# A change to a kernel

A Trainium2 kernel in raw Bass. Each change is traced through the code before it is run; then its result is given, and at the end why.

## The inputs

From the reference program:

~~~python
D_MODEL = 1024
BATCH = 1
SEQ = 512
DEPTH = 1
N_META = 16
ATTN_HEADS = 8
ATTN_HEAD_DIM = 64
ATTN_WIDTH = ATTN_HEADS * ATTN_HEAD_DIM
IDX_HEADS = 8
IDX_HEAD_DIM = 64
IDX_SCALE = (IDX_HEADS ** -0.5) * (IDX_HEAD_DIM ** -0.5)
ATTN_SCALE = ATTN_HEAD_DIM ** -0.5
TOPK_MAX = 256
Q_BLOCK = 128
HGRN_HEADS = 4
HGRN_KEY_DIM = 128
HGRN_VAL_DIM = 128
HGRN_WIDTH = HGRN_HEADS * HGRN_VAL_DIM
CHUNK = 64
MIX_WIDTH = ATTN_WIDTH + HGRN_WIDTH
IN_WIDTH = 4 * ATTN_WIDTH + IDX_HEADS * IDX_HEAD_DIM + IDX_HEAD_DIM + IDX_HEADS + 4 * HGRN_WIDTH
ROPE_THETA = 500000.0
ROPE_FRACTION = 4
EPS = 1e-6
kernel_name = "hymba_dsa_hgrn2_hybrid"
_drawn_inputs = setup_inputs
def setup_inputs(seed: int = 0) -> dict:
    key = jax.random.key(seed)
    ks = jax.random.split(key, 12)
    f32 = jnp.float32
    return {
        "x": jax.random.normal(ks[0], (BATCH, SEQ, D_MODEL), f32),
        "meta_tokens": jax.random.normal(ks[1], (N_META, D_MODEL), f32),
        "mix_norm": 1.0 + 0.05 * jax.random.normal(ks[2], (DEPTH, D_MODEL), f32),
        "w_in": jax.random.normal(ks[3], (DEPTH, D_MODEL, IN_WIDTH), f32) * D_MODEL ** -0.5,
        "idx_k_norm_g": 1.0 + 0.05 * jax.random.normal(ks[4], (DEPTH, IDX_HEAD_DIM), f32),
        "idx_k_norm_b": 0.02 * jax.random.normal(ks[5], (DEPTH, IDX_HEAD_DIM), f32),
        "attn_out_norm": 1.0 + 0.05 * jax.random.normal(ks[6], (DEPTH, ATTN_WIDTH), f32),
        "hgrn_lb_logits": 0.5 * jax.random.normal(ks[7], (DEPTH + 1, HGRN_WIDTH), f32),
        "hgrn_out_norm": 1.0 + 0.05 * jax.random.normal(ks[8], (DEPTH, HGRN_VAL_DIM), f32),
        "w_out": jax.random.normal(ks[9], (DEPTH, MIX_WIDTH, D_MODEL), f32) * MIX_WIDTH ** -0.5,
        "final_norm": 1.0 + 0.05 * jax.random.normal(ks[10], (D_MODEL,), f32),
    }
def setup_inputs(seed=0):
    import zlib
    import numpy as np
    out = dict(_drawn_inputs(seed))
    spreads = {}
    factors = {'attn_out_norm': 3.068, 'hgrn_lb_logits': 2.737, 'hgrn_out_norm': 2.949}
    for name, (base, spread) in spreads.items():
        noise = np.random.default_rng([zlib.crc32(name.encode()), seed]).standard_normal(out[name].shape)
        drawn = base * np.exp(spread * noise) if base else spread * noise
        out[name] = __import__('jax').numpy.asarray(drawn.astype(out[name].dtype))
    for name, factor in factors.items():
        out[name] = (out[name] * factor).astype(out[name].dtype)
    return out
~~~

## The kernel

This version passes the check below. Parts that the changes do not touch are left out, as marked.

~~~python
from contextlib import ExitStack
import numpy as np
import concourse.bass as bass
from concourse import mybir
ACT = mybir.ActivationFunctionType
ALU = mybir.AluOpType
AX = mybir.AxisListType
F32 = mybir.dt.float32
F32R = mybir.dt.float32r
U8 = mybir.dt.uint8
P = 128
SEQ, D, NMETA = 512, 1024, 16
HEADS, HD = 8, 64
AW = HEADS * HD
GH, GK = 4, 128
TILES = SEQ // P
META = TILES
KC = D // P
QUARTERS = 4
KQ = KC // QUARTERS
TOPK = min(256, SEQ // 4)
RAW, RING, PROBS = 3, 6, 4
LEVELS = 7
TOP_OPS = 9
LAG = 5
INF_LEVEL = LEVELS
EPS = 1e-6
ATTN_SCALE = HD ** -0.5
IDX_SCALE = (8 ** -0.5) * (64 ** -0.5)
NEG = -1.0e30
TAKEN = -3.0e38
IKW = 72
GROUPS = {
# ... lines 34 to 46 left out
ORDER = list(GROUPS)
def row_chunk(g, k):
    return (k + KC // 2) % KC if g in ("o0", "o1") else k
def level_tables():
    u, p = np.meshgrid(np.arange(P), np.arange(P), indexing="ij")
# ... lines 52 to 58 left out
    after = (u > p).astype(np.float32)
# ... lines 60 to 65 left out
    pieces = [s == t] + [level == l for l in (4, 3, 2, 1, 0)]
    kept = np.stack(pieces, 1).astype(np.float32)
    return sums, after, kept
PIECES = 7
BLOCKS = [(0, 64, 64, 128), (0, 32, 32, 64), (64, 96, 96, 128)]
def rope_tables():
    half = HD // 4 // 2
    inv = np.float32(500000.0) ** (-np.arange(half, dtype=np.float32) * np.float32(2.0) / np.float32(2 * half))
    pos = np.zeros((P, TILES + 1), np.float32)
    for t in range(TILES):
        pos[:, t] = NMETA + t * P + np.arange(P)
    pos[:NMETA, META] = np.arange(NMETA)
    ang = (pos[:, :, None] * inv.astype(np.float32)).astype(np.float32)
    cos, sin = np.cos(ang.astype(np.float64)), np.sin(ang.astype(np.float64))
    return (np.concatenate([cos, cos], 2).astype(np.float32), np.concatenate([-sin, sin], 2).astype(np.float32))
def schedule():
    s = []
    def proj(g, i):
        s.append(("proj", g, GROUPS[g][2][i]))
    def weights(g, *qs):
        s.extend(("weights", g, q) for q in qs)
    def group(g, between=None):
        units = GROUPS[g][2]
        nxt = ORDER[ORDER.index(g) + 1] if g != ORDER[-1] else None
        between, last = between or {}, len(s)
        for i in range(len(units)):
            if nxt:
                weights(nxt, *[q for q in range(2) if i == max(0, min(q + 1, len(units) - 2))])
            if i == len(units) - 1 and nxt:
                n = len(s) - last
                s.insert(last + (n * 2 // 3 if i else n), ("weights", nxt, 2))
                s.append(("weights", nxt, 3))
            proj(g, i)
            last = len(s)
            s.extend(between.get(i, []))
    def gates(t, hp, levels):
        return [("gate", t, hp, l) for l in levels]
    def turn(t, hp):
        last = (t, hp) == (TILES - 1, 1)
        nt, nhp = (t, 1) if hp == 0 else (t + 1, 0)
        out = [("piece", t, hp, 0)]
        if hp == 1 and not last:
            out += [("kT", nt)]
        out += [("piece", t, hp, 1), ("piece", t, hp, 2)]
        if hp == 0 and t:
            out += [("state", t - 1)]
        out += gates(t, hp, [3, 2, 1, 0, INF_LEVEL])
        if last:
            return out + [("piece", t, hp, j) for j in range(3, PIECES)] + [("out", t), ("mixH", t)]
        if hp == 1:
            out += [("suffix", t)]
        out += [("decay", nt, nhp, 1)]
        for j in range(3, PIECES):
            out += [("piece", t, hp, j)]
            if j < PIECES - 1:
                out += gates(nt, nhp, [LEVELS + 2 - j])
        out += [("decay", nt, nhp, 0)]
        if hp == 0 and t:
            out += [("mixH", t - 1)]
        if hp == 1:
            out += [("out", t)]
        return out
    def index(b):
        return [("index", b, h) for h in range(8)]
    def attend(first, last):
        out = []
        for n in range(first, last):
            b, h = divmod(n, HEADS)
            if b < TILES:
                out.append(("probT", b, h))
            ahead, ah = divmod(n + 3, HEADS)
            if ahead < TILES:
                if ah == 0:
                    out.append(("meta", ahead))
                out.append(("score", ahead, ah))
                if ah == HEADS - 1:
                    out.append(("pmeta", ahead))
            if n:
                pb, ph = divmod(n - 1, HEADS)
                if pb < TILES:
                    out.append(("pv", pb, ph))
                if ph == HEADS - 3:
                    out.append(("metaT", pb))
                if ph == HEADS - 1:
                    out.append(("attn", pb))
                if ph == 1 and pb:
                    out.append(("mixA", pb - 1))
                if ph == 2 and pb:
                    out.append(("mixT", pb - 1, 0))
        return out
    rounds = [(kind, r, b) for r in range(TOPK // 8) for kind in ("find", "take") for b in range(1, TILES)]
    def top(n, steps=()):
        out, steps, n = [], list(steps), min(n, len(rounds))
        for i in range(n):
            out.append(rounds.pop(0))
            out += steps[len(steps) * i // n:len(steps) * (i + 1) // n]
        return out + (steps if n == 0 else [])
    s += [("norm", 0), ("hT", 0, 0)]
    weights("hf", 0)
    s += [("hT", 0, 1), ("norm", 1)]
    weights("hf", 1, 2)
    s += [("hT", 1, 0), ("hT", 1, 1), ("norm", 2)]
    weights("hf", 3)
    s += [("floor", 0)]
    group("hf", {0: [("hT", 2, 0), ("hT", 2, 1), ("norm", 3), ("floor", 1)],
                 1: [("hT", 3, 0), ("hT", 3, 1), ("norm", META), ("gate f", 0)],
                 2: [("gate f", 1), ("hT", META, 0), ("hT", META, 1)], 3: [("gate f", 2), ("gate f", 3)],
                 4: [("gate f", META)]})
    group("ikw", {0: [("ikT",)]})
    logs = [("log", t) for t in GROUPS["hf"][2]]
    group("iq", {0: [logs[0], ("kiT",), ("ropeT", "iq", 1)],
                 1: [logs[1], ("ropeT", "iq", 2)] + index(1),
                 2: [logs[2], ("ropeT", "iq", 3)] + index(2)[0:4]})
    T = TOP_OPS
    group("hi", {0: [logs[3]] + index(2)[4:], 1: [logs[4]] + index(3)[0:4], 2: index(3)[4:], 3: top(T), 4: top(T)})
    group("hq", {0: top(T, [("suffix", META), ("kT", 0)]), 1: top(T, [("state", META)]),
                 2: top(T, [("decay", 0, 0, 1), ("decay", 0, 0, 0)]),
                 3: top(T, gates(0, 0, [6, 5, 4]))})
    group("hg", {0: turn(0, 0), 1: turn(0, 1), 2: turn(1, 0), 3: turn(1, 1)})
    group("ag", {0: turn(2, 0), 1: turn(2, 1), 2: turn(3, 0), 3: turn(3, 1)})
    group("ak", {0: top(T) + [("ropeT", "ak", META)], 1: top(T) + [("ropeT", "ak", 0)],
                 2: top(T) + [("ropeT", "ak", 1)], 3: top(T) + [("ropeT", "ak", 2)], 4: top(96)})
    group("aq", {0: [("biases",), ("ropeT", "ak", 3)], 1: [("ropeT", "aq", 0)], 2: [("ropeT", "aq", 1)], 3: [("ropeT", "aq", 2)]})
    group("av", {0: [("ropeT", "aq", 3), ("meta", 0), ("score", 0, 0), ("score", 0, 1), ("score", 0, 2)],
                 1: attend(0, 7), 2: attend(7, 13) + [("mixT", 0, 1)],
                 3: attend(13, 18) + [("mixT", 1, 1)], 4: [("mixT", 2, 1)] + attend(18, 22)})
    group("o0", {0: [("mixT", 3, 1)] + attend(22, 26), 1: attend(26, 30),
                 2: attend(30, 33) + [("mixA", 3), ("mixT", 3, 0)]})
    group("o1", {1: [("final", 0)], 2: [("final", 1)], 3: [("final", 2), ("final", 3)]})
    return s
SCHEDULE = schedule()
FILL = {"meta": 4, "kiT": 8, "ropeT": 2, "out": 2, "decay": 0.5, "state": 1, "index": 1, "score": 1,
        "probT": 1, "pv": 1, "metaT": 1, "attn": 1, "mixT": 1, "ikT": 1, "suffix": 1,
        "pieces": (0.6, 0.6, 1.2, 1, 1, 1.3, 1.3)}
def fill_before(step, part):
    if step[0] == "piece":
        return FILL["pieces"][step[3]]
    return FILL.get(step[0], 0)
def tensor_order():
    order, between = [], []
    for step in SCHEDULE:
        if step[0] == "proj":
            _, g, t = step
            needs = {}
            for i, (s, _) in enumerate(between):
                if s[0] == "hT" and (s[1] == t or g in ("hq", "ikw")) or g in ("o0", "o1") and s == ("mixT", t, 1):
                    needs[0] = i + 1
                if g in ("o0", "o1") and s == ("mixT", t, 0):
                    needs[KC // 2] = min(i + 1 + LAG, len(between))
            first = needs.get(0, 0)
            order += between[:first]
            between = between[first:]
            want = np.cumsum([fill_before(*s) for s in between])
            done = 0
            for k in range(KC):
                while k and done < needs.get(k, 0) - first:
                    order.append(between[done])
                    done += 1
                order.append((step, k))
                while done < len(between) and (k == KC - 1 or want[done] * (KC - 1) <= (k + 1) * want[-1]):
                    order.append(between[done])
                    done += 1
            between = []
        else:
            between.append((step, None))
    early = [(("proj", "o1", 0), k) for k in range(KC // 2)]
    order = [o for o in order if o not in early]
    wait = order.index((("mixT", TILES - 1, 0), None))
    return order[:wait] + early + order[wait:] + between
TENSOR_ORDER = tensor_order()
class Order:
    def __init__(self, keys):
        self.keys = list(keys)
        self.n = {k: i for i, k in enumerate(self.keys)}
        assert len(self.n) == len(self.keys), [k for k in self.keys if self.keys.count(k) > 1][:5]
    def at(self, key):
        return self.n[key] + 1
class Banks:
    def __init__(self, full, free, turns):
        self.full, self.free = full, free
        self.order = Order([k for k, _ in turns])
        self.bank = dict(turns)
        seen = {}
        self.turn = {}
        for k, b in turns:
            self.turn[k] = seen.get(b, 0)
            seen[b] = self.turn[k] + 1
    def wait_free(self, eng, key):
        if self.turn[key]:
            eng.wait_ge(self.free[self.bank[key]], self.turn[key])
    def wait_full(self, eng, key):
        eng.wait_ge(self.full, self.order.at(key))
    def wait_freed(self, eng, key):
        eng.wait_ge(self.free[self.bank[key]], self.turn[key] + 1)
    def freed(self, key):
        return self.free[self.bank[key]]
def units():
    return [s[1:] for s in SCHEDULE if s[0] == "proj"]
def hymba_layer(nc, x, meta_tokens, mix_norm, w_in, idx_g, idx_b, attn_g, lb_logits, hgrn_g, w_out,
                final_g, t_ident, t_cos, t_sin, t_sums, t_after, t_kept, t_causal, out):
    with ExitStack() as ctx:
        def sb(name, shape, dt=F32, where=ctx):
            return where.enter_context(nc.sbuf_tensor(name, shape, dt))
        def sem(name):
            return ctx.enter_context(nc.semaphore(name))
# ... lines 271 to 279 left out
        after = sb("after", [P, P], F32R)
        kept = sb("kept", [P, PIECES - 1, P], U8)
# ... lines 282 to 316 left out
        with ExitStack() as r2:
# ... lines 318 to 322 left out
            E = sb("E", [P, LEVELS + 1, 2, P], where=r2)
            q_inf = sb("q_inf", [P, GH, P], where=r2)
            A = sb("A", [P, GH, P], where=r2)
            S = sb("S", [P, GH, GK], where=r2)
            hkT = sb("hkT", [P, GH, P], where=r2)
            k_end = sb("k_end", [P, 512], where=r2)
        with ExitStack() as r2:
            kT = sb("kT", [P, 4, SEQ], where=r2)
            kmT = sb("kmT", [P, 4, 2 * NMETA], where=r2)
            V = sb("V", [P, TILES, 512], where=r2)
# ... lines 333 to 346 left out
        bank = [ctx.enter_context(nc.psum_tensor(f"bank{i}", [P, 512], F32)) for i in range(8)]
# ... lines 348 to 379 left out
        def of(*kinds):
            return [s for s in SCHEDULE if s[0] in kinds]
        pj = Banks(full["pj"], free["pj"], [(u, i % 2) for i, u in enumerate(units())])
        tr_keys = of("hT", "kT", "ikT", "kiT", "ropeT", "probT", "metaT", "mixT")
        tr = Banks(full["tr"], free["tr"], [(k, 2 + i % 2) for i, k in enumerate(tr_keys)])
# ... lines 385 to 401 left out
        mi = Banks(full["mi"], free["mi"], mi_turns)
        quarters = Order([s[1:] for s in of("weights")])
        def lo_on_pool(n):
            g, q = quarters.keys[n]
            return q == 1 if g == "hf" else q % 2 == 0 if g in ("ikw", "iq") else True
# ... lines 407 to 409 left out
        def wait_lo(eng, key):
            if key in lo_pool.n:
                eng.wait_ge(s_wlo_pool, lo_pool.at(key))
            else:
                eng.wait_ge(s_wlo_dve, lo_dve.at(key))
        def wait_slot_used(eng, n):
            if n >= RING:
                g, q = quarters.keys[n - RING]
                if q == QUARTERS - 1:
                    pj.wait_full(eng, (g, GROUPS[g][2][-1]))
                else:
                    eng.wait_ge(s_wused, used.at((g, q)))
# ... lines 422 to 444 left out
        def rows_of(t):
            return NMETA if t == META else P
        def cols_of(t):
            return slice(SEQ, SEQ + NMETA) if t == META else slice(t * P, (t + 1) * P)
        def temp_of(u):
            return temp[0:(rows_of(u[1]) if u[0] == "hf" else P), temps.n[u] % 2, :]
        def f_of(t):
            if t == META:
                return k_end[0:NMETA, :]
            return E[:, :, :, :].rearrange("p l h t -> p (l h t)")[:, t * 512:(t + 1) * 512]
        def wait_temp(eng, u):
            n = temps.n[u]
            if n < 2:
                return
            old = temps.keys[n - 2]
            if old[0] == "hf":
                eng.wait_ge(s_fk, hfs.at(old[1]))
            else:
                pj.wait_freed(eng, old)
        def heads_of(ap, n=HEADS):
            return ap.rearrange("p (h d) -> p h d", h=n)
        block = ctx.enter_context(nc.Block())
        @block.sync
        def _(sp):
            def load_x(t):
                r = rows_of(t)
                n = norms.n[t]
                if n >= 3:
                    tr.wait_full(sp, ("hT", norms.keys[n - 3], 1))
                src = meta_tokens if t == META else x[0, t * P:(t + 1) * P, :]
                sp.dma_start(x_t[0:r, n % 3, :], src).then_inc(s_xin[t], 16)
            def load_w(n):
                g, q = quarters.keys[n]
                c0, width, _ = GROUPS[g]
                w = w_out[0] if g in ("o0", "o1") else w_in[0]
                k0 = row_chunk(g, q * KQ)
                src = w[k0 * P:(k0 + KQ) * P, c0:c0 + width]
                if n >= RAW:
                    wait_lo(sp, quarters.keys[n - RAW])
                sp.dma_start(w_raw[:, n % RAW, :, 0:width], src.rearrange("(k p) c -> p k c", p=P))\
                    .then_inc(s_raw[n % RAW], 16)
            def load_tables():
                sp.dma_start(staged[:, 0:1024], t_sums).then_inc(s_staged, 16)
                sp.dma_start(staged[:, 1024:1152], t_after).then_inc(s_staged, 16)
                sp.dma_start(staged[:, 1152:1152 + 6 * P], t_kept.rearrange("p j t -> p (j t)")).then_inc(s_staged, 16)
                sp.dma_start(cos[:], t_cos).then_inc(s_rot, 16)
                sp.dma_start(sin[:], t_sin).then_inc(s_rot, 16)
                sp.dma_start(bias[0][:], t_causal).then_inc(s_causal, 16)
# ... lines 493 to 505 left out
            for n in range(5, len(quarters.keys)):
                load_w(n)
                if quarters.keys[n] == ("o0", 0):
                    pj.wait_freed(sp, ("av", META))
                    sp.wait_ge(s_vzero, 2)
                    for h in range(HEADS):
                        sp.dma_start(V_meta[h * NMETA:(h + 1) * NMETA, h * HD:(h + 1) * HD],
                                     v_row[:, h * HD:(h + 1) * HD]).then_inc(s_vm, 16)
                    sp.dma_start(fb[:], final_g.rearrange("(o c) -> o c", o=1).broadcast_to([P, D])).then_inc(s_fb, 16)
                if quarters.keys[n] == ("hg", 1):
                    sp.wait_ge(s_acc, rels.at((3, 7)))
                    sp.dma_start(gain_a[:], attn_g[0:1, :].broadcast_to([P, 512])).then_inc(s_gains, 16)
                    sp.dma_start(gain_h[:], hgrn_g[0:1, :].broadcast_to([P, GK])).then_inc(s_gains, 16)
                if quarters.keys[n] == ("ikw", 3):
                    tr.wait_full(sp, ("hT", META, 1))
                    sp.dma_start(idx_gb[:, 0, :], idx_g[0:1, :].broadcast_to([P, 64])).then_inc(s_idxg, 16)
                    sp.dma_start(idx_gb[:, 1, :], idx_b[0:1, :].broadcast_to([P, 64])).then_inc(s_idxg, 16)
                if quarters.keys[n] == ("o0", 3):
                    sp.wait_ge(s_mixH, 4)
# ... lines 525 to 531 left out
        def _(pool):
            steps = [0]
            def link(ins):
                steps[0] += 1
                ins.then_inc(s_p, 1)
                pool.wait_ge(s_p, steps[0])
            def rstd(dst, src, scale, done, r=P, eps=EPS):
                link(pool.tensor_scalar(dst, src, scale, eps, ALU.mult, ALU.add))
                pool.tensor_tensor(dst, dst, mhalf[0:r, 0:dst.shape[1]], ALU.pow).then_inc(done, 1)
            link(pool.memset(mhalf, -0.5))
            pool.memset(A[:, :, :], 0.0).then_inc(s_azero, 1)
            for step in SCHEDULE:
# ... lines 544 to 579 left out
                elif kind == "proj" and step[1:] == ("ak", META):
                    sd.wait_full(pool, ("decay", 3, 1, 0, 1))
                    pool.memset(kmT[:, :, :], 0.0).then_inc(s_vzero, 1)
                    tr.wait_full(pool, ("kT", 3))
                    pool.wait_ge(s_X, gates.at((3, 1, INF_LEVEL)))
                    pool.wait_ge(s_kend, suffixes.at(2))
# ... lines 586 to 595 left out
        def _(act):
            steps = [0]
            def link(ins):
                steps[0] += 1
                ins.then_inc(s_a, 1)
                act.wait_ge(s_a, steps[0])
            act.dma_start(gb[:], mix_norm[0:1, :].broadcast_to([P, D])).then_inc(s_gb, 16)
            act.dma_start(ident[:], t_ident).then_inc(s_ident, 16)
            def weights_hi(g, q):
                n = quarters.n[(g, q)]
                width = GROUPS[g][1]
                wait_slot_used(act, n)
                act.wait_ge(s_raw[n % RAW], 16 * (n // RAW + 1))
                ins = act.activation(w_hi[:, n % RING, :, 0:width], w_raw[:, n % RAW, :, 0:width], ACT.Copy)
                ins.then_inc(s_whi, 1)
            def unit(g, t):
# ... lines 612 to 616 left out
                if g in ("hf", "hq", "hg", "ag"):
                    wait_temp(act, u)
                    pj.wait_full(act, u)
                    ins = act.activation(temp_of(u), src[0:r, :], ACT.Tanh, scale=0.5)
                    ins.then_inc(pj.freed(u) if g == "hf" else s_tanh, 1)
                elif g == "hi":
                    pj.wait_full(act, u)
                    act.activation(hv[0:r, t, :], src[0:r, :], ACT.Copy).then_inc(pj.freed(u), 1)
                elif g == "av":
                    pj.wait_full(act, u)
                    act.wait_ge(s_mixH, 4)
                    dst = v_row[:, :] if t == META else V[:, t, :]
                    act.activation(dst, src[0:r, :], ACT.Copy).then_inc(pj.freed(u), 1)
                elif g == "ikw":
                    pj.wait_full(act, u)
                    act.activation(ikT[0:IKW, :], src[0:IKW, :], ACT.Copy).then_inc(pj.freed(u), 1)
                else:
                    n = ropes.n[u]
                    if n >= 2:
                        tr.wait_full(act, ("ropeT",) + ropes.keys[n - 2])
                    pj.wait_full(act, u)
                    act.activation(rows[0:r, n % 2, :], src[0:r, :], ACT.Copy).then_inc(pj.freed(u), 1)
            for step in SCHEDULE:
                kind = step[0]
# ... lines 641 to 651 left out
                elif kind == "hT":
# ... lines 653 to 656 left out
                    act.activation(hT_hi[:, 4 * half:4 * half + 4, cols_of(t)],
                                   b[:, :].rearrange("p (k t) -> p k t", k=4)[:, :, 0:r], ACT.Copy).then_inc(s_hhi, 1)
                elif kind == "weights":
                    weights_hi(*step[1:])
                elif kind == "proj":
                    unit(*step[1:])
                elif kind == "log":
                    t = step[1]
                    r = rows_of(t)
                    if hfs.n[t] == 0:
                        act.wait_ge(s_staged, 48)
                        act.activation(sums[:, :, :].rearrange("p l t -> p (l t)"), staged[:, 0:1024], ACT.Copy)
                        act.activation(after[:], staged[:, 1024:1152], ACT.Copy)
                    act.wait_ge(s_fk, hfs.at(t))
                    link(act.activation(f_of(t), f_of(t), ACT.Ln))
                    act.activation(g_hi[0:r, t, :], f_of(t), ACT.Copy).then_inc(s_ghi, 1)
                elif kind == "ikT":
                    tr.wait_full(act, step)
                    act.activation(ik_row[:, :, :], bank[tr.bank[step]][:, 0:TILES * IKW]
                                   .rearrange("p (t c) -> p t c", t=TILES), ACT.Copy).then_inc(tr.freed(step), 1)
                elif kind == "kiT":
                    tr.wait_full(act, step)
                    act.activation(kiT[:, :], bank[tr.bank[step]][:, :], ACT.Copy).then_inc(tr.freed(step), 1)
                elif kind == "ropeT":
                    _, g, t = step
                    b4 = bank[tr.bank[step]][:, :].rearrange("p (j t) -> p j t", j=4)
                    tr.wait_full(act, step)
                    if g == "iq":
                        ins = act.activation(qiT[:, :, (t - 1) * P:t * P], b4, ACT.Copy)
                    elif g == "aq":
                        ins = act.activation(qT[:, :, t * P:(t + 1) * P], b4, ACT.Copy)
                    elif t == META:
                        act.wait_ge(s_vzero, 2)
                        act.activation(kmT[0:HD, :, 0:NMETA], b4[0:HD, :, 0:NMETA], ACT.Copy)
                        ins = act.activation(kmT[HD:P, :, NMETA:2 * NMETA], b4[HD:P, :, 0:NMETA], ACT.Copy)
                    else:
                        ins = act.activation(kT[:, :, t * P:(t + 1) * P], b4, ACT.Copy)
                    ins.then_inc(tr.freed(step), 1)
                elif kind == "index":
                    _, b, h = step
                    n = rels.n[(b, h)]
                    if n >= 2:
                        act.wait_ge(s_acc, n - 1)
                    sd.wait_full(act, step)
                    w = (b + 1) * P
                    act.activation(rel[:, n % 2, 0:w], bank[sd.bank[step]][:, 0:w], ACT.Relu)\
                        .then_inc(sd.freed(step), 1)
                elif kind == "kT":
                    t = step[1]
                    tr.wait_full(act, step)
                    if kTs.n[t]:
                        mi.wait_full(act, ("piece", t - 1, 1, 0))
                        act.wait_ge(s_X, gates.at((t - 1, 1, INF_LEVEL)))
                    act.activation(hkT[:, :, :], bank[tr.bank[step]][:, :].rearrange("p (h t) -> p h t", h=GH),
                                   ACT.Copy).then_inc(tr.freed(step), 1)
                elif kind == "decay":
                    _, t, hp, half = step
                    n = pairs.n[(t, hp)]
                    if n:
                        mi.wait_full(act, ("piece",) + pairs.keys[n - 1] + (2 if half else PIECES - 1,))
                        act.wait_ge(s_X, gates.at(pairs.keys[n - 1] + (INF_LEVEL,)))
                    for i in range(2):
                        key = step + (i,)
                        sd.wait_full(act, key)
                        act.activation(E[:, 4 * half:4 * half + 4, i, :],
                                       bank[sd.bank[key]][:, :].rearrange("p (l t) -> p l t", l=4), ACT.Exp)\
                            .then_inc(sd.freed(key), 1)
                elif kind == "suffix":
                    t = step[1]
                    r = rows_of(t)
                    mi.wait_full(act, step)
                    if suffixes.n[t]:
                        mi.wait_full(act, ("state", suffixes.keys[suffixes.n[t] - 1]))
                    act.activation(k_end[0:r, :], bank[6][0:r, :], ACT.Exp).then_inc(mi.freed(step), 1)
                elif kind == "out":
                    t = step[1]
                    mi.wait_full(act, step)
                    if outs.n[t]:
                        act.wait_ge(s_mixH, mixHs.at(outs.keys[outs.n[t] - 1]))
                    act.activation(o_row[:, :], bank[7][:, :], ACT.Copy, scale=0.5).then_inc(mi.freed(step), 1)
                    mi.wait_freed(act, step)
                    for h in range(GH):
                        link(act.activation(junk[:, :], o_row[:, h * GK:(h + 1) * GK], ACT.Square,
                                            accum_out=ms_h[:, h:h + 1])) if h < GH - 1 else \
                            act.activation(junk[:, :], o_row[:, h * GK:(h + 1) * GK], ACT.Square,
                                           accum_out=ms_h[:, h:h + 1]).then_inc(s_osq, 1)
                elif kind == "meta":
                    b = step[1]
                    mi.wait_full(act, step)
                    if b >= 2:
                        tr.wait_full(act, ("metaT", b - 2))
                    else:
                        act.wait_ge(s_mixH, 4)
                    act.activation(pm[:, b % 2, :], bank[6][:, 0:P], ACT.Copy).then_inc(mi.freed(step), 1)
                elif kind == "pmeta":
                    act.wait_ge(s_pmsub, pmetas.at(step[1]))
                    half = pm[:, step[1] % 2, :]
                    act.activation(half, half, ACT.Exp, scale=ATTN_SCALE).then_inc(s_pmexp, 1)
                elif kind == "score":
                    _, b, h = step
# ... lines 757 to 760 left out
                elif kind == "probT":
# ... lines 762 to 765 left out
                    if n >= 2:
                        act.wait_ge(s_pv, n - 1)
                    act.activation(probT[:, n % 2, 0:w], bank[tr.bank[step]][:, 0:w], ACT.Copy)\
                        .then_inc(tr.freed(step), 1)
                elif kind == "metaT":
                    tr.wait_full(act, step)
                    if step[1]:
                        mi.wait_full(act, ("attn", step[1] - 1))
                    act.activation(pmT[:, :], bank[tr.bank[step]][:, 0:P], ACT.Copy).then_inc(tr.freed(step), 1)
                elif kind == "attn":
                    mi.wait_freed(act, step)
                    act.activation(attn_squares, attn_row, ACT.Square, accum_out=ms_a).then_inc(s_asq, 1)
                elif kind == "mixT":
                    _, t, half = step
                    tr.wait_full(act, step)
                    act.activation(hT_hi[:, 4 * half:4 * half + 4, cols_of(t)],
                                   bank[tr.bank[step]][:, :].rearrange("p (k t) -> p k t", k=4), ACT.Copy)\
                        .then_inc(s_mhi, 1)
                elif kind == "final":
# ... lines 785 to 791 left out
        def _(dve):
            steps = [0]
            def mark(ins):
                steps[0] += 1
                ins.then_inc(s_v, 1)
                return steps[0]
            def link(ins):
                dve.wait_ge(s_v, mark(ins))
            def over_heads(ap, n=HEADS, d=HD):
                return ap.rearrange("p (h o) -> p h o", o=1).broadcast_to([P, n, d])
            def rope(rot, rot_swapped, c, sn, tmp):
                mark(dve.tensor_tensor(tmp, rot_swapped, sn, ALU.mult))
                dve.wait_ge(s_v, steps[0])
                link(dve.tensor_tensor(rot, rot, c, ALU.mult))
                return dve.tensor_tensor(rot, rot, tmp, ALU.add)
            def silu(u, dst):
                z = temp_of(u)
                dve.wait_ge(s_tanh, silus.at(u))
                dve.scalar_tensor_tensor(out=dst, in0=z, scalar=1.0, in1=bank[pj.bank[u]][:, :], op0=ALU.add,
                                         op1=ALU.mult).then_inc(pj.freed(u), 1)
            last_round = {}
            for step in SCHEDULE:
# ... lines 814 to 835 left out
                elif kind == "hT" or kind == "mixT":
# ... lines 837 to 843 left out
                    dve.tensor_tensor(hT_lo[at], bank[tr.bank[step]][:, :].rearrange("p (k t) -> p k t", k=4)[:, :, 0:r],
                                      hT_hi[at].bitcast(F32), ALU.subtract).then_inc(tr.freed(step), 1)
                elif kind == "weights" and step[1:] in lo_dve.n:
                    g, q = step[1:]
# ... lines 848 to 855 left out
                elif kind == "proj":
# ... lines 857 to 875 left out
                    elif g in ("o0", "o1"):
# ... lines 877 to 880 left out
                        yt = y[:, t, half * 512:(half + 1) * 512]
                        dve.tensor_tensor(yt, yt, bank[pj.bank[u]][:, :], ALU.add).then_inc(pj.freed(u), 1)
                elif kind == "gate f":
                    t = step[1]
                    r = rows_of(t)
                    z = temp_of(("hf", t))
                    pj.wait_freed(dve, ("hf", t))
                    link(dve.tensor_tensor(z, z, half_span[0:r, :], ALU.mult))
                    link(dve.tensor_tensor(f_of(t), z, middle[0:r, :], ALU.add))
                    dve.tensor_scalar(hk[0:r, t, :], f_of(t), -1.0, 1.0, ALU.mult, ALU.add).then_inc(s_fk, 1)
                elif kind == "ikT":
# ... lines 892 to 906 left out
                    dve.wait_ge(s_idxg, 32)
                    gain = idx_gb[:, 0:1, :].broadcast_to(per_tile)
                    shift = idx_gb[:, 1:2, :].broadcast_to(per_tile)
                    link(dve.tensor_tensor(two, two, over_heads(ik_rs, TILES, 64), ALU.mult))
                    link(dve.tensor_tensor(two, two, gain, ALU.mult))
# ... lines 912 to 934 left out
                elif kind == "find":
                    b = step[2]
                    dve.wait_ge(s_v, last_round[b])
                    last_round[b] = mark(dve.max(top8[:, b, :], bias[b][:, :]))
                elif kind == "take":
                    b = step[2]
                    dve.wait_ge(s_v, last_round[b])
                    last_round[b] = mark(dve.match_replace(bias[b][:, :], top8[:, b, :], bias[b][:, :], TAKEN))
                elif kind == "biases":
                    for b in range(1, TILES):
                        dve.wait_ge(s_v, last_round[b])
                        last_round[b] = mark(dve.tensor_scalar(bias[b][:, :], bias[b][:, :], 0.5 * TAKEN, NEG,
                                                               ALU.is_gt, ALU.mult))
                elif kind == "gate":
                    _, t, hp, l = step
                    for i in range(2):
                        sd.wait_freed(dve, ("decay", t, hp, int(l >= 4), i))
                    tr.wait_freed(dve, ("kT", t))
                    pair = slice(2 * hp, 2 * hp + 2)
                    keys, queries = hkT[:, pair, :], hqT[:, pair, t * P:(t + 1) * P]
                    if l == INF_LEVEL:
                        if hp == 0 and t:
                            mi.wait_full(dve, ("out", t - 1))
                        dve.tensor_copy(decay_end[:, t % 2, pair], E[:, INF_LEVEL, :, P - 1])
                        dve.tensor_tensor(q_inf[:, pair, :], E[:, INF_LEVEL, :, :], queries, ALU.mult).then_inc(s_X, 1)
                    else:
                        def halves(ap):
                            return ap.rearrange("p h (b two m) -> p h b two m", two=2, m=1 << l)
                        e = halves(E[:, l, :, :])
                        for side, z in ((0, keys), (1, queries)):
                            ins = dve.tensor_tensor(e[:, :, :, side, :], e[:, :, :, side, :],
                                                    halves(z)[:, :, :, side, :], ALU.mult)
                        ins.then_inc(s_X, 1)
                elif kind == "piece":
                    _, t, hp, j = step
                    pair = slice(2 * hp, 2 * hp + 2)
                    if (t, hp, j) == (0, 0, 0):
                        dve.wait_ge(s_azero, 1)
                        dve.wait_ge(s_kept, 1)
                    if j == 0 and hp == 0 and t:
                        mi.wait_full(dve, ("out", t - 1))
                    src = bank[mi.bank[step]][:, 0:2 * P].rearrange("p (h t) -> p h t", h=2)
                    mi.wait_full(dve, step)
                    if j:
                        mi.wait_freed(dve, ("piece", t, hp, j - 1))
                    if j == 1:
                        for s0, s1, t0, t1 in BLOCKS:
                            ins = dve.tensor_copy(A[s0:s1, pair, t0:t1], src[s0:s1, :, t0:t1])
                    else:
                        ins = dve.copy_predicated(A[:, pair, :], kept[:, max(j - 1, 0):max(j, 1), :].broadcast_to([P, 2, P]), src)
                    ins.then_inc(mi.freed(step), 1)
                elif kind == "suffix":
                    t = step[1]
                    r = rows_of(t)
                    mi.wait_freed(dve, step)
                    dve.tensor_tensor(k_end[0:r, :], k_end[0:r, :], hk[0:r, t, :], ALU.mult).then_inc(s_kend, 1)
                elif kind == "state":
                    t = step[1]
                    mi.wait_full(dve, step)
                    if t == META:
                        dve.tensor_copy(S[:, :, :], bank[6][:, :].rearrange("p (h v) -> p h v", h=GH))\
                            .then_inc(mi.freed(step), 1)
                    else:
                        mi.wait_full(dve, ("out", t))
                        for h in range(GH):
                            ins = dve.scalar_tensor_tensor(out=S[:, h, :], in0=S[:, h, :],
                                                           scalar=decay_end[:, t % 2, h:h + 1],
                                                           in1=bank[6][:, h * GK:(h + 1) * GK],
                                                           op0=ALU.mult, op1=ALU.add)
                        ins.then_inc(mi.freed(step), 1)
                elif kind == "mixH":
                    t = step[1]
                    dve.wait_ge(s_ors, mixHs.at(t))
                    o4 = o_row[:, :].rearrange("p (h v) -> p h v", h=GH)
                    link(dve.tensor_tensor(o4, o4, over_heads(rs_h, GH, GK), ALU.mult))
                    dve.wait_ge(s_gate, t + 1)
                    dve.scalar_tensor_tensor(out=mixH[:, t, :], in0=mixH[:, t, :], scalar=0.5, in1=o_row[:, :],
                                             op0=ALU.mult, op1=ALU.mult).then_inc(s_mixH, 1)
                elif kind == "meta":
                    b = step[1]
                    mi.wait_freed(dve, step)
                    link(dve.tensor_reduce(mmax[b % 2], pm[:, b % 2, :].rearrange("p (h m) -> p h m", h=HEADS), AX.X, ALU.max))
                elif kind == "score":
                    _, b, h = step
# ... lines 1019 to 1022 left out
                    dve.tensor_tensor_reduce(prob[:, h % PROBS, 0:w], bank[sd.bank[step]][:, 0:w], bias[b][:, :], 1.0,
                                             mmax[b % 2][:, h:h + 1], ALU.add, ALU.max, pmax[b % 2][:, h:h + 1])\
                        .then_inc(sd.freed(step), 1)
                    sd.wait_freed(dve, step)
                    dve.tensor_scalar(nmax[b % 2][:, h:h + 1], pmax[b % 2][:, h:h + 1], -ATTN_SCALE, None, ALU.mult)\
                        .then_inc(s_nmax, 1)
                elif kind == "pmeta":
                    half = step[1] % 2
                    pm3 = pm[:, half, :].rearrange("p (h m) -> p h m", h=HEADS)
                    dve.tensor_tensor(pm3, pm3, over_heads(pmax[half], HEADS, NMETA), ALU.subtract).then_inc(s_pmsub, 1)
                elif kind == "metaT":
                    b = step[1]
# ... lines 1035 to 1039 left out
                elif kind == "attn":
                    b = step[1]
                    mi.wait_full(dve, step)
                    dve.tensor_tensor(attn_row.rearrange("p (h d) -> p h d", h=HEADS),
                                      bank[7][:, :].rearrange("p (h d) -> p h d", h=HEADS), over_heads(prec), ALU.mult)\
                        .then_inc(mi.freed(step), 1)
                elif kind == "mixA":
                    b = step[1]
# ... lines 1048 to 1053 left out
                    dve.wait_ge(s_yrs, finals.at(t))
                    dve.wait_ge(s_fb, 16)
                    dve.scalar_tensor_tensor(out=y[:, t, :], in0=y[:, t, :], scalar=rs_f[:, t:t + 1], in1=fb[:, :],
                                             op0=ALU.mult, op1=ALU.mult).then_inc(s_fin, 1)
        @block.tensor
        def _(pe):
            pe.wait_ge(s_ident, 16)
            ready = set()
            def transposes(step, sources, width=P):
                b = bank[tr.bank[step]]
                tr.wait_free(pe, step)
                for i, src in enumerate(sources):
                    r, c = src.shape
                    ins = pe.transpose(b[0:c, width * i:width * i + r], src, ident[0:r, 0:r])
                ins.then_inc(full["tr"], 1)
            def project(u, k):
                g, t = u
                r = P if g == "hq" else rows_of(t)
                width = GROUPS[g][1]
                n0 = quarters.n[(g, 0)]
                cols = slice(0, SEQ) if g in ("hq", "ikw") else cols_of(t)
                b = bank[pj.bank[u]]
                if k == 0:
                    if g in ("o0", "o1"):
                        tr.wait_freed(pe, ("mixT", t, 1))
                    else:
                        for tt in ([0, 1, 2, 3] if g in ("hq", "ikw") else [t]):
                            for half in range(2):
                                tr.wait_freed(pe, ("hT", tt, half))
                    pj.wait_free(pe, u)
                last_unit = u[1] == GROUPS[g][2][-1]
                if k == KC // 2 and g in ("o0", "o1"):
                    tr.wait_freed(pe, ("mixT", t, 0))
                q, j = divmod(k, KQ)
                slot = (n0 + q) % RING
                if (g, q) not in ready:
                    wait_lo(pe, (g, q))
                    ready.add((g, q))
                row = row_chunk(g, k)
                h_hi, h_lo = hT_hi[:, row, cols], hT_lo[:, row, cols]
                m_hi, m_lo = w_hi[:, slot, j, 0:width], w_lo[:, slot, j, 0:width]
                if g == "hq":
                    c = slice(t * P, (t + 1) * P)
                    pairs = [(m_hi[:, c], h_hi), (m_hi[:, c], h_lo), (m_lo[:, c], h_hi)]
                elif g == "ikw":
                    pairs = [(m_hi, h_hi), (m_hi, h_lo), (m_lo, h_hi)]
                else:
                    pairs = [(h_hi, m_hi), (h_hi, m_lo), (h_lo, m_hi)]
                dst = b[0:IKW, :] if g == "ikw" else b[0:r, 0:512]
                for i, (a, m) in enumerate(pairs):
                    ins = pe.matmul(dst, a, m, start=(k == 0 and i == 0), stop=(k == KC - 1 and i == 2))
                if k == KC - 1:
                    ins.then_inc(full["pj"], 1)
                elif last_unit and j == KQ - 1:
                    ins.then_inc(s_wused, 1)
            for step, part in TENSOR_ORDER:
                kind = step[0]
                if kind == "hT":
                    _, t, half = step
                    r = rows_of(t)
                    pe.wait_ge(s_xn, norms.at(t))
                    transposes(step, [x_t[0:r, norms.n[t] % 3, k * P:(k + 1) * P] for k in range(4 * half, 4 * half + 4)])
                elif kind == "proj":
                    project(step[1:], part)
                elif kind == "ikT":
                    pj.wait_freed(pe, ("ikw", 0))
                    transposes(step, [ikT[0:IKW, t * P:(t + 1) * P] for t in range(TILES)], IKW)
                elif kind == "kiT":
                    pe.wait_ge(s_iktwo, 1)
                    transposes(step, [ik_two[:, t, :, :].rearrange("p two d -> p (two d)") for t in range(TILES)])
                elif kind == "ropeT":
# ... lines 1125 to 1127 left out
                    transposes(step, [rows[0:r, ropes.n[(g, t)] % 2, j * P:(j + 1) * P] for j in range(4)])
                elif kind == "kT":
                    t = step[1]
                    pe.wait_ge(s_fk, hfs.at(t))
                    transposes(step, [hk[:, t, j * P:(j + 1) * P] for j in range(4)])
                elif kind == "index":
# ... lines 1134 to 1136 left out
                    tr.wait_freed(pe, ("kiT",))
                    lanes = slice(64 * (h % 2), 64 * (h % 2) + 64)
                    w = (b + 1) * P
                    pe.matmul(bank[sd.bank[step]][:, 0:w], qiT[lanes, h // 2, (b - 1) * P:b * P], kiT[lanes, 0:w],
                              start=True, stop=True).then_inc(full["sd"], 1)
                elif kind == "decay":
                    _, t, hp, half = step
                    pe.wait_ge(s_glo, hfs.at(t))
                    m = sums[:, 4 * half:4 * half + 4, :].rearrange("p l t -> p (l t)")
                    for i in range(2):
                        key = step + (i,)
                        c = slice((2 * hp + i) * GK, (2 * hp + i + 1) * GK)
                        sd.wait_free(pe, key)
                        b = bank[sd.bank[key]]
# ... lines 1151 to 1170 left out
                elif kind == "piece":
# ... lines 1172 to 1174 left out
                    if j == 0:
                        tr.wait_freed(pe, ("kT", t))
                        for h in (2 * hp, 2 * hp + 1):
                            pj.wait_freed(pe, ("hq", h))
                    else:
                        pe.wait_ge(s_X, gates.at((t, hp, 5 if j == 1 else 6 - j)))
# ... lines 1181 to 1194 left out
                elif kind == "out":
                    t = step[1]
                    pe.wait_ge(s_X, gates.at((t, 1, INF_LEVEL)))
                    mi.wait_freed(pe, ("piece", t, 1, PIECES - 1))
                    prev = states.keys[outs.n[t]]
                    mi.wait_freed(pe, ("state", prev))
# ... lines 1201 to 1258 left out
def program(nc, arrays, out_shape):
    aps = []
    for name, a in arrays.items():
        aps.append(nc.dram_tensor(name, a.shape, mybir.dt.from_np(a.dtype), kind="ExternalInput").ap())
    aps.append(nc.dram_tensor("out_0_dram", out_shape, F32, kind="ExternalOutput").ap())
    hymba_layer(nc, *aps)
_INS = ["x", "meta_tokens", "mix_norm", "w_in", "idx_k_norm_g", "idx_k_norm_b", "attn_out_norm",
# ... lines 1266 to 1271 left out
    sums, after, kept = level_tables()
# ... lines 1273 to 1280 left out
~~~

## The check

Each version is built for the chip and then run in the instruction-level simulator with its race detector on. The run must end, and the outputs must be finite and agree with the reference within bounds. A version can fail by a data race, a semaphore race, a deadlock, NaN or inf, wrong values, a read of memory that it has not written, or a refusal by the build. The simulator fills memory that was never written with NaN and refuses most reads of bytes that still belong to an earlier tile. The race detector takes semaphore waits and drains, with what follows from them, as order. Queue order serves between TensorE's matmuls and transposes, except in the row-tile case below; on another engine it does not order a compute instruction's write after an earlier compute instruction's read, whatever the distance. It also counts as data races, when nothing orders them, two engines on one PSUM bank and 32-partition quadrant, reads included; two matmuls from different row tiles of one tiling mode into one bank and quadrant; and two Pool instructions in which different Q7 cores both read or both write the same 16 partitions, the cores being counted from each operand's start partition. A wait on an engine's compute instruction covers its earlier compute instructions. Most reads of SBUF or PSUM bytes last written under another tensor's name are refused, padding included.

## Change 1, to the kernel above

~~~diff
--- before.py
+++ after.py
@@ -160,10 +160,12 @@
             out.append(rounds.pop(0))
             out += steps[len(steps) * i // n:len(steps) * (i + 1) // n]
         return out + (steps if n == 0 else [])
-    s += [("norm", 0), ("hT", 0, 0)]
+    s += [("norm", 0)]
     weights("hf", 0)
-    s += [("hT", 0, 1), ("norm", 1)]
-    weights("hf", 1, 2)
+    s += [("hT", 0, 0), ("hT", 0, 1)]
+    weights("hf", 1)
+    s += [("norm", 1)]
+    weights("hf", 2)
     s += [("hT", 1, 0), ("hT", 1, 1), ("norm", 2)]
     weights("hf", 3)
     s += [("floor", 0)]
@@ -721,6 +723,15 @@
                         act.activation(E[:, 4 * half:4 * half + 4, i, :],
                                        bank[sd.bank[key]][:, :].rearrange("p (l t) -> p l t", l=4), ACT.Exp)\
                             .then_inc(sd.freed(key), 1)
+                elif kind == "piece" and step[3] == 1:
+                    _, t, hp, j = step
+                    pair = slice(2 * hp, 2 * hp + 2)
+                    src = bank[mi.bank[step]][:, 0:2 * P].rearrange("p (h t) -> p h t", h=2)
+                    mi.wait_full(act, step)
+                    mi.wait_freed(act, ("piece", t, hp, 0))
+                    for s0, s1, t0, t1 in BLOCKS:
+                        ins = act.activation(A[s0:s1, pair, t0:t1], src[s0:s1, :, t0:t1], ACT.Copy)
+                    ins.then_inc(mi.freed(step), 1)
                 elif kind == "suffix":
                     t = step[1]
                     r = rows_of(t)
@@ -965,7 +976,7 @@
                             ins = dve.tensor_tensor(e[:, :, :, side, :], e[:, :, :, side, :],
                                                     halves(z)[:, :, :, side, :], ALU.mult)
                         ins.then_inc(s_X, 1)
-                elif kind == "piece":
+                elif kind == "piece" and step[3] != 1:
                     _, t, hp, j = step
                     pair = slice(2 * hp, 2 * hp + 2)
                     if (t, hp, j) == (0, 0, 0):
@@ -977,12 +988,8 @@
                     mi.wait_full(dve, step)
                     if j:
                         mi.wait_freed(dve, ("piece", t, hp, j - 1))
-                    if j == 1:
-                        for s0, s1, t0, t1 in BLOCKS:
-                            ins = dve.tensor_copy(A[s0:s1, pair, t0:t1], src[s0:s1, :, t0:t1])
-                    else:
-                        ins = dve.copy_predicated(A[:, pair, :], kept[:, max(j - 1, 0):max(j, 1), :].broadcast_to([P, 2, P]), src)
-                    ins.then_inc(mi.freed(step), 1)
+                    dve.copy_predicated(A[:, pair, :], kept[:, max(j - 1, 0):max(j, 1), :].broadcast_to([P, 2, P]),
+                                        src).then_inc(mi.freed(step), 1)
                 elif kind == "suffix":
                     t = step[1]
                     r = rows_of(t)
@@ -1078,12 +1085,14 @@
                         tr.wait_freed(pe, ("mixT", t, 1))
                     else:
                         for tt in ([0, 1, 2, 3] if g in ("hq", "ikw") else [t]):
-                            for half in range(2):
-                                tr.wait_freed(pe, ("hT", tt, half))
+                            tr.wait_freed(pe, ("hT", tt, 0))
                     pj.wait_free(pe, u)
                 last_unit = u[1] == GROUPS[g][2][-1]
                 if k == KC // 2 and g in ("o0", "o1"):
                     tr.wait_freed(pe, ("mixT", t, 0))
+                elif k == KC // 2:
+                    for tt in ([0, 1, 2, 3] if g in ("hq", "ikw") else [t]):
+                        tr.wait_freed(pe, ("hT", tt, 1))
                 q, j = divmod(k, KQ)
                 slot = (n0 + q) % RING
                 if (g, q) not in ready:
~~~

### Trace

1. The diff, hunk by hunk.
 - Schedule: ("hT",0,0) moves behind weights hf 0, and ("norm",1) moves between weights hf 1 and hf 2. Touches the order of x_t, w_raw, w_hi and the tr banks.
 - ACT: new branch for ("piece",t,hp,1). It reads an mi bank, writes A in three blocks and increments `mi.freed(step)`.
 - DVE: the piece branch is limited to j != 1.
 - DVE: the block copies go, and `copy_predicated` alone remains.
 - PE `project`: at k == 0 only hT half 0 is awaited; half 1 is awaited at k == 4.

2. Schedule. Old order: norm 0, hT00, W0, hT01, norm 1, W1, W2, hT10, hT11, norm 2, W3. New: norm 0, W0, hT00, hT01, W1, norm 1, W2, hT10, hT11, norm 2, W3. Could a key order change? `tr_keys` comes from hT in the order 00, 01, 10, 11, which is unchanged, so banks 2, 3, 2, 3 stay. The quarters keep the order hf 0, 1, 2, 3, and the norms keep 0, 1, 2. Only interleaving within each engine moves.

3. Can the interleaving deadlock? ACT takes hf 0 before hT00: it needs s_raw[0] >= 16, which comes from the SP load with n = 0 < RAW, so no lo wait. The load of n = 3 waits for lo of n = 0. Lo of hf 0 is on DVE (`q == 1` puts only hf 1 on Pool). DVE now does W0 lo before hT00; it presumably needs whi of hf 0, which ACT also issues before hT00. No reversed dependency arises. PE's transposes hT00 need s_xn from norm 0, which precedes both. For norm 1, its DVE/ACT/Pool parts follow W1: Pool does lo hf 1 after hi hf 1, then norm 1. SP's first loads are in the partly omitted lines, but n = 0, 1, 2 need no lo wait, and W2 after norm 1 keeps all engines in one list order. The norm and lo bodies are left out; ACT, DVE and Pool walk the same SCHEDULE, so their waits on each other's earlier steps resolve.

4. PE order for these steps. `tensor_order` places all non-proj steps before ("proj","hf",first unit). needs[0] for hf unit t is the position of hT with s[1] == t plus one, so both hT halves precede k == 0 in the queue. The half 1 wait at k = 4 is for an already issued transpose, so it adds no cycle.

5. Does moving the half 1 wait leave k < 4 reading unready bytes? `row_chunk(g,k)` is k for non-o groups. k = 0..3 reads hT rows 0..3, which are half 0: `hT_hi[:, 4*half:4*half+4, cols]`. k = 4..7 reads half 1. The branch `elif k == KC // 2` follows an if requiring o0/o1, so it fires for every other group. `tr.wait_freed(("hT",tt,0))` is free[bank] >= turn+1, incremented by DVE after hT_lo, where DVE has waited for the ACT write s_hhi (in omitted lines; the subtract reads hT_hi, so it needs that).

6. Banks in detail: hT00 bank 2 turn 0, hT01 bank 3 turn 0, hT10 bank 2 turn 1. Half 0 always lands in bank 2 and half 1 in bank 3. Could a removed k = 0 wait have protected something else, such as the wait on full in a later use? PE waits on bank 3 now occur at k = 4 before row 4 is read. For hq and ikw, four tiles times 2 waits are split likewise. META for hq is not read: cols 0..511. The semaphores free[2] and free[3] are only raised in order by one bank's users; after hT come users freed by ACT (ikT, kiT, ropeT), each gated through PE's `wait_free`. A late wait for an old count remains satisfied, though the race detector could object if a wait can be met by different increments; increments are ordered by the turns, so no ambiguity.

7. One more reader: o0/o1 overwrite of hT by mixT. ACT's mixT writes hT_hi columns, needing the projections that read those columns done; unchanged, as projection completion covers it. Pure waits moved do not alter that.

8. Piece 1 on ACT, order of the list. In `turn`: piece 0, [kT nt], piece 1, piece 2, [state], gates 3,2,1,0,INF, ... ACT's preceding steps for turn(t,hp): decay, and for hp == 1 the `kT` step of nt, which waits for `mi.wait_full(("piece", t, 1, 0))` and `s_X >= gates.at((t,1,INF_LEVEL))`. The code: `if kTs.n[t]: mi.wait_full(act, ("piece", t - 1, 1, 0)); act.wait_ge(s_X, gates.at((t - 1, 1, INF_LEVEL)))`. With nt = 1: ACT executes kT 1 before piece (0,1,1), as kT stands between piece 0 and piece 1.

9. Who raises s_X to gates.at((0,1,INF))? DVE, at gate (0,1,INF), which stands behind piece (0,1,2) in the list. Does DVE reach it while ACT is parked in kT 1? DVE at piece (0,1,2): `if j: mi.wait_freed(dve, ("piece", 0, 1, 1))`. That free increment now comes only from ACT's piece (0,1,1), behind kT 1 in ACT's in-order queue.

10. Does any other route free it? `mi.freed(step)` for j = 1 is raised only in the new ACT branch; DVE's branch has `step[3] != 1`. So the question is whether wait_freed is a real wait: it is `free[bank] >= turn+1`. If another key's later turn on that bank could raise the count, it would need PE's `wait_free` for that turn, which waits for turn+1 too. Hence the count cannot be met otherwise. The mi_turns list is left out, but piece 1 has one bank and one turn in any such list.

11. The cycle, then: ACT kT 1 waits on s_X from DVE gate (0,1,INF); DVE is held at piece (0,1,2) for piece (0,1,1) freed; ACT piece (0,1,1) stands after kT 1. Could gate (0,1,INF) be earlier in DVE's list? `gates(t, hp, [3, 2, 1, 0, INF_LEVEL])` is added after `("piece", t, hp, 2)`. It appears only there; the hoisted gates are `LEVELS + 2 - j` = 6, 5, 4 for j = 3, 4, 5, and INF_LEVEL is 7. Could `gates.at` name a lower count? s_X is incremented once per gate step on DVE in list order, and `.at` is index + 1, so the required value includes INF's own increment.

12. Does `kTs.n[1]` hold nonzero? The kT steps are kT 0 in group hq, then kT 1, 2, 3, so kTs.n[1] = 1 (kTs is defined in omitted lines; the passing code uses it with t - 1, which only makes sense for that order). The condition fires. The kT step appears when hp == 1 and not last, so turn(0,1) is first; turn(0,0) has no kT and passes: ACT's piece (0,0,1) follows piece (0,0,0), freed by DVE, with no return.

13. In the earlier version, DVE did piece 1 itself, and ACT's wait in kT was only on DVE's progress, so no cycle existed. The wait protects hkT, which DVE gates of tile 0 still read.

14. Remaining places of piece 1. ACT reads PSUM and writes SBUF fp32 at block partitions 0, 32 and 64: legal. A's memset is covered through DVE's s_azero wait before piece 0, whose freed increment ACT awaits. PE's out step waits for piece 6 freed, which DVE raises after piece 1 by its chain. A rewrite by ACT for tile t+1 follows DVE's piece 0 of that tile, which waited for out t. For hp = 0 that is explicit; for hp = 1 it follows through piece order. DVE's piece 2 waits for freed of piece 1. No race is found.

15. Weighing. The schedule move and the split hT wait close: row 3 belongs to half 0, and half 1 is awaited at k = 4. The piece move meets a certain cycle at turn (0,1), independent of timing: ACT in kT 1, DVE at piece (0,1,2). PE then starves on the later gates and pieces. The forecast is a deadlock.

Verdict before the run: it deadlocks (chance of passing: 3 in 100).

### Result

The version deadlocked.

~~~text
DeadlockException: Deadlock detected!
simulate(): machine quiescent with 14 timeline(s) still parked — deadlock:
  Core 0: DVE waits for ACT, ACT waits for DVE.
  Core 0: DVE is stuck at I-1657 (CopyPredicated, kernel.py:991): mi_free7 (Sem197) is 3 and must be >= 4. ACT I-692 (Activation, kernel.py:733) would add 1, but comes 4 instructions after I-687, where ACT is stuck; 28 more instructions would add to it.
  Core 0: ACT is stuck at I-687 (Activation, kernel.py:712): s_X (Sem151) is 11 and must be >= 16. DVE I-1662 (TensorTensor, kernel.py:976) would add 1, but comes 3 instructions after I-1657, where DVE is stuck; 52 more instructions would add to it.
  Core 0: PL is stuck at I-272 (TensorScalarPtr, kernel.py:541): s_osq (Sem157) i
~~~

## Trying a fix

Steps 9 and 11 found it: DVE at piece (0,1,2) needs mi_free7 at 4, ACT's piece (0,1,1) stands behind kT 1, and kT 1 needs s_X at 16 against 11. Placing kT after piece 1 in `turn` breaks the cycle for every tile; hkT keeps its wait.

~~~diff
--- before.py
+++ after.py
@@ -104,8 +104,8 @@
         last = (t, hp) == (TILES - 1, 1)
         nt, nhp = (t, 1) if hp == 0 else (t + 1, 0)
-        out = [("piece", t, hp, 0)]
+        out = [("piece", t, hp, 0), ("piece", t, hp, 1)]
         if hp == 1 and not last:
             out += [("kT", nt)]
-        out += [("piece", t, hp, 1), ("piece", t, hp, 2)]
+        out += [("piece", t, hp, 2)]
         if hp == 0 and t:
             out += [("state", t - 1)]
~~~

ACT now frees piece 1 before it parks in kT, so DVE can pass piece 2 and reach the INF gate. The order of keys within the tr and mi banks stays, and the list length stays, so the inserted weights steps keep their index. The PE queue changes slightly through `want`. The remaining risk is a race on A or on the free counts now raised by both ACT and DVE; the chain of `wait_freed` orders these. Chance of passing: 88 in 100.

The patched version passed the check.

The run confirms the cure for the checker (the patched version was not run on a chip): the simulation ends with ACT still copying piece 1. All hunks of the change stay, but no run tested the schedule move or the split hT wait alone. The patch adds no wait; it gives up the early place of kT ahead of piece 1. On PE that is a direct change too: `tensor_order` keeps the list order, so the transposes of kT follow piece 1, and `want` is not the only thing that changes the queue. The forecast's word on the mi order rested on the left-out `mi_turns`. The printed code shows no second place to mend.

## Why change 1 failed

The rule that decides the case comes from the code: two in-order engines that each wait for a later increment of the other can never go on. Before the change DVE copied piece 1 itself, so ACT parked in kT 1 held back nothing that DVE needed to reach its gates. The Trainium skill's TensorE page calls ScalarE and VectorE strict FIFO, and its hang page lists unsatisfiable semaphore waits as a cause, so a chip would hang too (not run).

The trace in hindsight. The forecast was right and by the true cause; steps 8 to 12 decided it. Step 14 is false in "block partitions 0, 32 and 64": `BLOCKS` gives start partitions 0, 0 and 64. Step 13 is false in "was only on DVE's progress": the kT branch also waits on PE, through `tr.wait_full(act, step)` and `mi.wait_full(act, ("piece", t - 1, 1, 0))`. Step 4 is false in "places all non-proj steps before": only `between[:first]`, up to the last transpose that the unit needs, is put ahead of k == 0, and the rest is interleaved with the unit's parts; both hT halves of the unit's tile still precede k == 0. Steps 3, 5 and 7 rested partly on left-out bodies. The patched version keeps the schedule move, with `("norm", 1)` behind weights hf 1, as well as the split hT wait and ACT's piece 1, and it passed, which settles those doubts for the checker.

To carry over. When a step moves to another in-order engine, list the waits that stand ahead of it in that engine's queue and check that none needs progress which any engine, the old one included, can make only after the moved step.
